# A change to a kernel

A Trainium2 kernel in Tile. Each change is traced through the code before it is run; then its result is given, and at the end why.

## The inputs

From the reference program:

~~~python
D_MODEL = 1024
BATCH = 1
SEQ = 1024
DEPTH = 1
DEC_BATCH = 8
DEC_SEQ = 1
PAST_LEN = 8192
PAGE_SIZE = 128
D_INNER_M = 2 * D_MODEL
P_M = 64
H_M = D_INNER_M // P_M
G_M = 4
HG_M = H_M // G_M
N_M = 128
CONV_M = D_INNER_M + 2 * G_M * N_M
H_G = 8
DK = 128
DV = 128
CONV_G = 2 * H_G * DK + H_G * DV
CONV_K = 4
CHUNK = 64
D_FF = ((8 * D_MODEL // 3 + 255) // 256) * 256
PLE_DIM = 256
DT_MIN = 0.001
DT_MAX = 0.1
EPS = 1e-6
IN_SIZES = (D_INNER_M, CONV_M, H_M, CONV_G, H_G * DV, H_G, H_G, 2 * D_MODEL)
N_IN = sum(IN_SIZES)
kernel_name = "hybrid_ssd_gdn_gated_merge_step"
_drawn_inputs = setup_inputs
def setup_inputs(seed: int = 0) -> dict:
    key = jax.random.key(seed)
    ks = iter(jax.random.split(key, 48))
    f32 = jnp.float32
    def nrm(shape, scale):
        return jax.random.normal(next(ks), shape, f32) * scale
    def gain(shape):
        return 1.0 + nrm(shape, 0.02)
    def dt_bias(shape):
        u = jax.random.uniform(next(ks), shape, f32)
        dt = jnp.exp(u * (math.log(DT_MAX) - math.log(DT_MIN)) + math.log(DT_MIN))
        return dt + jnp.log(-jnp.expm1(-dt))
    def a_log(shape):
        return jnp.log(jax.random.uniform(next(ks), shape, f32, 1.0, 16.0))
    L = DEPTH
    return {
        "x_prompt": nrm((BATCH, SEQ, D_MODEL), 1.0),
        "x_sample": nrm((DEC_BATCH, DEC_SEQ, D_MODEL), 1.0),
        "p_prompt": nrm((DEPTH, BATCH, SEQ, PLE_DIM), 1.0),
        "p_sample": nrm((DEPTH, DEC_BATCH, DEC_SEQ, PLE_DIM), 1.0),
        "state_ssm": nrm((DEPTH, DEC_BATCH, H_M, P_M, N_M), 0.1),
        "state_ssm_conv": nrm((DEPTH, DEC_BATCH, CONV_K - 1, CONV_M), 1.0),
        "state_gdn": nrm((DEPTH, DEC_BATCH, H_G, DK, DV), 0.1),
        "state_gdn_conv": nrm((DEPTH, DEC_BATCH, CONV_K - 1, CONV_G), 1.0),
        "norm_mix": gain((L, D_MODEL)),
        "w_in": nrm((L, D_MODEL, N_IN), D_MODEL ** -0.5),
        "ssm_conv_w": nrm((L, CONV_K, CONV_M), CONV_K ** -0.5),
        "ssm_conv_b": nrm((L, CONV_M), 0.01),
        "ssm_dt_bias": dt_bias((L, H_M)),
        "ssm_a_log": a_log((L, H_M)),
        "ssm_d": 1.0 + nrm((L, H_M), 0.1),
        "ssm_norm": gain((L, D_INNER_M)),
        "gdn_conv_w": nrm((L, CONV_K, CONV_G), CONV_K ** -0.5),
        "gdn_dt_bias": dt_bias((L, H_G)),
        "gdn_a_log": a_log((L, H_G)),
        "gdn_norm": gain((L, DV)),
        "w_branch_ssm": nrm((L, D_INNER_M, D_MODEL), D_INNER_M ** -0.5),
        "w_branch_gdn": nrm((L, H_G * DV, D_MODEL), (H_G * DV) ** -0.5),
        "w_out": nrm((L, D_MODEL, D_MODEL), D_MODEL ** -0.5),
        "norm_ffn": gain((L, D_MODEL)),
        "w_ffn_in": nrm((L, D_MODEL, 2 * D_FF), D_MODEL ** -0.5),
        "w_ffn_out": nrm((L, D_FF, D_MODEL), D_FF ** -0.5),
        "norm_pl": gain((L, D_MODEL)),
        "w_pl_gate": nrm((L, D_MODEL, D_MODEL), D_MODEL ** -0.5),
        "w_pl_proj": nrm((L, PLE_DIM, D_MODEL), PLE_DIM ** -0.5),
        "norm_final": gain((D_MODEL,)),
    }
def setup_inputs(seed=0):
    import zlib
    import numpy as np
    out = dict(_drawn_inputs(seed))
    spreads = {}
    factors = {'ssm_conv_b': 3.012,
     'ssm_norm': 5.667,
     'gdn_norm': 8.0,
     'norm_ffn': 4.778,
     'norm_pl': 8.0,
     'norm_final': 2.919}
    for name, (base, spread) in spreads.items():
        noise = np.random.default_rng([zlib.crc32(name.encode()), seed]).standard_normal(out[name].shape)
        drawn = base * np.exp(spread * noise) if base else spread * noise
        out[name] = __import__('jax').numpy.asarray(drawn.astype(out[name].dtype))
    for name, factor in factors.items():
        out[name] = (out[name] * factor).astype(out[name].dtype)
    return out
~~~

## The kernel

This version passes the check below. Parts that the changes do not touch are left out, as marked.

~~~python
from contextlib import ExitStack
import concourse.bass as bass
import concourse.tile as tile
from concourse import mybir
from concourse._compat import with_exitstack
from concourse.masks import make_identity
F32 = mybir.dt.float32
F32R = mybir.dt.float32r
AF = mybir.ActivationFunctionType
ALU = mybir.AluOpType
AX = mybir.AxisListType
PSUM = bass.MemoryType.PSUM
DRAM = bass.MemoryType.DRAM
P = 128
D = 1024
KD = 8
NP = 1024
NB = 8
NT = NP + NB
CHUNKS = ((0, 344), (344, 344), (688, 344))
PARTS = ((0, 384), (384, 384), (768, 264))
C = 128
NC = NP // C
EPS = 1e-6
# ... lines 25 to 42 left out
):
    nc = tc.nc
    V, S, G, TE = nc.vector, nc.scalar, nc.gpsimd, nc.tensor
    dma = nc.sync.dma_start
    w_in, w_branch_ssm, w_branch_gdn, w_out = w_in[0], w_branch_ssm[0], w_branch_gdn[0], w_out[0]
    w_ffn_in, w_ffn_out, w_pl_gate, w_pl_proj = w_ffn_in[0], w_ffn_out[0], w_pl_gate[0], w_pl_proj[0]
    cp = ctx.enter_context(tc.tile_pool(name="cp", bufs=1, reuse_waits="tile"))
    wp = ctx.enter_context(tc.tile_pool(name="wp", bufs=2, reuse_waits="tile"))
    slab = ctx.enter_context(tc.tile_pool(name="slab", bufs=1, reuse_waits="tile"))
    dr = ctx.enter_context(tc.tile_pool(name="dr", bufs=1, space=DRAM))
    pd = ctx.enter_context(tc.tile_pool(name="pd", bufs=3, space=PSUM))
    pt = ctx.enter_context(tc.tile_pool(name="pt", bufs=2, space=PSUM))
    py = ctx.enter_context(tc.tile_pool(name="py", bufs=2, space=PSUM))
    pz = ctx.enter_context(tc.tile_pool(name="pz", bufs=1, space=PSUM))
    def bc(ap, axis, shape):
        return ap.unsqueeze(axis).to_broadcast(shape)
    def mm(o, l, r, start=True, stop=True):
        TE.matmul(o, l, r, start=start, stop=stop)
    ident = cp.tile([P, P], F32, name="ident")
    make_identity(nc, ident)
    ones = cp.tile([P, P], F32, name="ones")
# ... lines 64 to 76 left out
    b_eps = bias_col(EPS, "b_eps")
    b_epsq = bias_col(128.0 * EPS, "b_epsq")
    gcols = cp.tile([P, 41], F32, name="gcols")
    cwm = cp.tile([P, 120], F32, name="cwm")
    cwg = cp.tile([P, 96], F32, name="cwg")
    G_MIX, G_FFN, G_PL, G_SSM, G_GDN = 0, 8, 16, 24, 40
    def const_cols(pool):
        r0 = pool.tile([41, P], F32, name="r0")
        for src, o, n in ((norm_mix, 0, 8), (norm_ffn, 8, 8), (norm_pl, 16, 8), (ssm_norm, 24, 16), (gdn_norm, 40, 1)):
            dma(r0[o : o + n, :], src[0].rearrange("(k p) -> k p", p=P))
        r1 = pool.tile([120, P], F32, name="r1")
# ... lines 88 to 90 left out
        r2 = pool.tile([96, P], F32, name="r2")
# ... lines 92 to 94 left out
            t = pt.tile([P, 512], F32, name="pt")
# ... lines 96 to 114 left out
    def dense(wt, acts, evac, chunks=CHUNKS):
        n = len(acts)
        for t0, tn in chunks:
            ps = pd.tile([P, 512], F32, name="pd")
            o = ps[:, :tn]
            for i, (ah, al) in enumerate(acts):
# ... lines 121 to 124 left out
                mm(o, wl, h, False, i == n - 1)
            evac(t0, tn, o)
    def hilo(h, l, src):
        S.copy(h, src)
        V.tensor_tensor(l, src, h.bitcast(F32), ALU.subtract)
# ... lines 130 to 134 left out
    G.memset(wsm, 0.0)
    with (
        tc.tile_pool(name="p0", bufs=1, side="right", reuse_waits="tile") as p0,
        tc.tile_pool(name="p0x", bufs=4, side="right", reuse_waits="tile") as p0x,
    ):
        gmix_bc = p0.tile([P, D], F32, name="gmix_bc")
        for tt in range(9):
            n = P if tt < 8 else NB
            xt = p0x.tile([P, D], F32, name="xt", bufs=9)
            dma(xt[:n], x_prompt[0, tt * P : tt * P + P, :] if tt < 8 else x_sample[:, 0, :])
            if tt == 0:
                dma(gmix_bc, norm_mix[0].partition_broadcast(P))
# ... lines 147 to 149 left out
            sq = p0x.tile([P, D], F32, name="sq")
            ss = p0x.tile([P, 1], F32, name="ss", bufs=9)
            S.activation(sq[:n], xt[:n], AF.Square, accum_out=ss[:n])
            sd = p0x.tile([P, 1], F32, name="sd", bufs=9)
            S.activation(sd[:n], ss[:n], AF.Sqrt, bias=b_eps[:n], scale=1.0 / D)
            rs = p0x.tile([P, 1], F32, name="rs", bufs=9)
            V.reciprocal(rs[:n], sd[:n])
            xn = p0x.tile([P, D], F32, name="xn")
            V.scalar_tensor_tensor(xn[:n], xt[:n], rs[:n], gmix_bc[:n], ALU.mult, ALU.mult)
            for q in range(2):
                t = pt.tile([P, 512], F32, name="pt")
                tv = t.rearrange("p (k c) -> p k c", k=4)
                for k in range(4):
                    kk = 4 * q + k
                    TE.transpose(tv[:, k, :n], xn[:n, kk * P : kk * P + P], ident[:n, :n])
# ... lines 165 to 170 left out
    acum_d = dr.tile([NR, NP], F32, name="acum_d")
    ea_d = dr.tile([NR, NP], F32, name="ea_d")
# ... lines 173 to 181 left out
    y_d = dr.tile([16, P, NP], F32, name="y_d")
    og_d = dr.tile([8, P, NP], F32, name="og_d")
# ... lines 184 to 186 left out
    kt_d = dr.tile([8, P, NP], F32, name="kt_d")
    vb_d = dr.tile([8, P, NC, P], F32, name="vb_d")
    bcd_d = dr.tile([2, 4, NB, P], F32, name="bcd_d")
    stA = ExitStack()
    ca_ = stA.enter_context(tc.tile_pool(name="ca_", bufs=1, reuse_waits="tile"))
# ... lines 192 to 198 left out
    dcol = ca_.tile([P, 16], F32, name="dcol")
    betab = ca_.tile([P, 8, 8], F32, name="betab")
    dtp = ca_.tile([P, 16, NB], F32, name="dtp")
    dcp = ca_.tile([P, 16, NB], F32, name="dcp")
    xdec = ca_.tile([P, 16, NB], F32, name="xdec")
    zdec = ca_.tile([P, 16, NB], F32, name="zdec")
    bdec = ca_.tile([P, 4, NB], F32, name="bdec")
    cdec = ca_.tile([P, 4, NB], F32, name="cdec")
    kqdec = ca_.tile([P, 8, 2, NB], F32, name="kqdec")
    vdec = ca_.tile([P, 8, NB], F32, name="vdec")
    fkb = ca_.tile([P, NC, 8], F32, name="fkb")
    fkg = ca_.tile([P, NC, 8], F32, name="fkg")
    ydec = [cp.tile([P, 4, NB], F32, name=f"ydec{g}") for g in range(4)]
    odec = cp.tile([P, 8, NB], F32, name="odec")
    pA = ExitStack()
    mgp = pA.enter_context(tc.tile_pool(name="mgp", bufs=2, reuse_waits="tile"))
    def raw_proj(col, dst):
        t = mgp.tile([P, NT], F32, name="mg")
        dense(load_w(w_in[:, col : col + P], 8), hacts, lambda t0, tn, o: S.copy(t[:, t0 : t0 + tn], o))
# ... lines 218 to 223 stand in the diff
        G.memset(bias, 0.0)
        G.memset(acol, 0.0)
        dma(bias[0:32], ssm_dt_bias.rearrange("o h -> h o"))
        dma(bias[R_A:NR], gdn_dt_bias.rearrange("o h -> h o"))
        dma(acol[0:32], ssm_a_log.rearrange("o h -> h o"))
        dma(acol[R_A:NR], gdn_a_log.rearrange("o h -> h o"))
        S.activation(acol, acol, AF.Exp)
        V.tensor_scalar(acol, acol, -1.0, None, ALU.mult)
# ... lines 232 to 234 left out
        def ev(t0, tn, o):
            S.activation(x1[:, t0 : t0 + tn], o[:NR], AF.Identity, bias=bias)
# ... lines 237 to 245 left out
        S.activation(ta, ta, AF.Exp, scale=-1.0)
        V.tensor_scalar(tb, ta, 2.0, None, ALU.add)
        V.reciprocal(tb, tb)
# ... lines 249 to 251 left out
        for k in (15, 13, 11, 9, 7, 5, 3):
            V.scalar_tensor_tensor(td, td, 1.0 / k, tb, ALU.add, ALU.mult)
        V.scalar_tensor_tensor(td, td, 1.0, ta, ALU.add, ALU.mult)
        V.tensor_scalar(x1, x1, 0.0, None, ALU.max)
        dtb = pr.tile([NR, NT], F32, name="dtb")
        V.scalar_tensor_tensor(dtb, td, 2.0, x1, ALU.mult, ALU.add)
# ... lines 258 to 263 left out
        for c in range(NC):
            V.tensor_tensor_scan(acum[:, c], one72, da[:, c * C : c * C + C], 0.0, ALU.mult, ALU.add)
        dma(acum_d.rearrange("r (c l) -> r c l", c=NC), acum)
        q1 = tb[:, :NP].rearrange("r (c l) -> r c l", c=NC)
        V.tensor_tensor(q1, acum[:, :, C - 1 : C].to_broadcast([NR, NC, C]), acum, ALU.subtract)
        S.activation(q1, q1, AF.Exp)
        ea = td[:, :NP]
# ... lines 271 to 274 left out
        S.activation(sm[:, 1], da[:, NP:NT], AF.Exp)
        V.tensor_copy(sm[:, 2], dtb[:, NP:NT])
        for j in range(3):
            dma(small_d[j].rearrange("(r c) -> r c", c=8), sm[:, j])
        dma(clast.rearrange("p r c -> p (r c)"), small_d[0].partition_broadcast(P))
        dma(decb.rearrange("p r c -> p (r c)"), small_d[1].partition_broadcast(P))
        dtb_bc = pr.tile([P, NR, 8], F32, name="dtb_bc")
        dma(dtb_bc.rearrange("p r c -> p (r c)"), small_d[2].partition_broadcast(P))
# ... lines 283 to 285 left out
        dma(d_bc, ssm_d[0].partition_broadcast(P))
        for hh in range(2):
            q = slice(64 * hh, 64 * hh + 64)
            V.tensor_copy(dcol[q], d_bc[q, hh::2])
            V.tensor_copy(dtp[q], dtb_bc[q, hh:32:2, :])
            V.tensor_copy(dcp[q], decb[q, hh:32:2, :])
        for src, dst in ((acum, colA), (dtb, colB), (q1, colQ)):
            for q in range(2):
                t = pt.tile([P, 512], F32, name="pt")
                tv = t[:, : 4 * NR].rearrange("p (c r) -> p c r", c=4)
                for c in range(4):
                    cc = 4 * q + c
                    a = src[:, cc] if src is not dtb else dtb[:, cc * C : cc * C + C]
                    TE.transpose(tv[:, c], a, ident[:NR, :NR])
                V.tensor_copy(dst[:, 4 * q : 4 * q + 4], tv)
# ... lines 301 to 309 stand in the diff
            self.name = name
            self.h = hist.tile([P, 24, 24], F32, name="h_" + name)
# ... lines 312 to 318 stand in the diff
                    TE.transpose(t[:, k * 24 : k * 24 + 24], st[:, k * P : k * P + P], ident[:24, :24])
                S.copy(self.h[:, 4 * q : 4 * q + 4], t[:, :96].rearrange("p (k s) -> p k s", k=4))
        def proj(self, t, col, out, dec):
            raw = conv.tile([P, RAWW], F32, name="raw")
            G.memset(raw[:, 0:3], 0.0)
            rd = raw[:, 3 + NP :].rearrange("p (b j) -> p b j", j=4)
            G.tensor_copy(rd[:, :, 0:3], self.h[:, t].rearrange("p (b j) -> p b j", j=3))
            def ev(t0, tn, o):
                n = min(tn, NP - t0)
                S.copy(raw[:, 3 + t0 : 3 + t0 + n], o[:, :n])
                if n < tn:
                    S.copy(rd[:, :, 3], o[:, n:])
            dense(load_w(w_in[:, col : col + P], 8), hacts, ev)
            G.tensor_copy(self.tail[:, t, 0:3], raw[:, NP : NP + 3])
            G.tensor_copy(self.tail[:, t, 3:].rearrange("p (b j) -> p b j", j=3), rd[:, :, 1:4])
            ca = conv.tile([P, CONVN], F32, name="ca", bufs=1)
            w = [self.cw[:, 24 * j + t : 24 * j + t + 1] for j in range(4)]
            if self.bias:
                V.tensor_scalar(ca, raw[:, 0:CONVN], w[0], self.cw[:, 96 + t : 97 + t], ALU.mult, ALU.add)
            else:
                V.tensor_scalar(ca, raw[:, 0:CONVN], w[0], None, ALU.mult)
            for j in range(1, 4):
                V.scalar_tensor_tensor(ca, raw[:, j : j + CONVN], w[j], ca, ALU.mult, ALU.add)
            S.activation(out, ca[:, :NP], AF.Silu)
            S.activation(dec, ca[:, 3 + NP :: 4], AF.Silu)
        def states(self, pool):
            for q in range(6):
# ... lines 346 to 357 stand in the diff
            S.activation(out[:, t0 : t0 + n], o[:, :n], func)
            if n < tn:
                S.activation(dec, o[:, n:], func)
        dense(load_w(w_in[:, col : col + P], 8), hacts, ev)
    with (
# ... lines 363 to 368 stand in the diff
            dma(kt_d[h], kq[:, 0])
            gdnc.proj(h, COL_Q + h * P, kq[:, 1], kqdec[:, h, 1])
            ss = g2.tile([P, 2, NC], F32, name="ss")
            for i in range(2):
                for q in range(2):
                    c4 = slice(4 * q, 4 * q + 4)
                    t = pt.tile([P, 512], F32, name="pt")
                    for c in range(4):
                        cs = (4 * q + c) * C
                        TE.transpose(t[:, c * C : c * C + C], kq[:, i, cs : cs + C], ident)
                    tv = t.rearrange("p (c d) -> p c d", c=4)
                    if i == 0:
                        ktok = g2.tile([P, 4, P], F32, name="ktok")
                        S.copy(ktok, tv)
                        dma(ktok_d[h, :, c4], ktok)
                    sq = g2.tile([P, 4, P], F32, name="sq")
                    S.activation(sq, tv, AF.Square)
                    V.tensor_reduce(ss[:, i, c4], sq, AX.X, ALU.add)
            v = g1.tile([P, NP], F32, name="vt")
            gdnc.proj(16 + h, COL_V + h * P, v, vdec[:, h])
            for q in range(2):
                c4 = slice(4 * q, 4 * q + 4)
                t = pt.tile([P, 512], F32, name="pt")
                for c in range(4):
                    cs = (4 * q + c) * C
                    TE.transpose(t[:, c * C : c * C + C], v[:, cs : cs + C], ident)
                vb = g2.tile([P, 4, P], F32, name="vb")
                V.tensor_tensor(
                    vb, t.rearrange("p (c d) -> p c d", c=4), bc(colB[:, c4, R_B + h], 2, [P, 4, P]), ALU.mult
                )
                dma(vb_d[h, :, c4], vb)
            S.activation(ss[:, 0], ss[:, 0], AF.Sqrt, bias=b_eps)
            S.activation(ss[:, 1], ss[:, 1], AF.Sqrt, bias=b_epsq, scale=128.0)
            V.reciprocal(ss, ss)
# ... lines 403 to 406 left out
            t = pt.tile([P, 512], F32, name="pt")
            TE.transpose(t[:16, :P], cols.rearrange("p i c -> p (i c)"), ident)
# ... lines 409 to 411 left out
            bb = g1.tile([P, 2, NC, C], F32, name="bb")
            dma(bb.rearrange("p i c l -> p (i c l)"), rk_d[h].rearrange("r l -> (r l)").partition_broadcast(P))
            gb = g2.tile([P, NC, C], F32, name="gb")
            dma(gb.rearrange("p c l -> p (c l)"), acum_d[R_A + h].partition_broadcast(P))
# ... lines 416 to 418 left out
            V.tensor_tensor(qn, qn, bb[:, 1], ALU.mult)
            V.tensor_tensor(qg, qg, qn, ALU.mult)
            dma(qg_d[h], qg)
            G.affine_select(
                gb, gb, pattern=[[0, NC], [1, C]], compare_op=ALU.is_ge, fill=-1e30, base=0, channel_multiplier=-1
            )
            G.affine_select(
                bb[:, 0], bb[:, 0], pattern=[[0, NC], [1, C]], compare_op=ALU.is_gt, fill=0.0, base=0,
                channel_multiplier=-1,
            )
            for c in range(NC):
                S.activation(gb[:, c], gb[:, c], AF.Exp, bias=ncolA[:, c, R_A + h : R_A + h + 1])
            at = g2.tile([P, NC, 2, C], F32, name="at")
            for q in range(4):
                t = py.tile([P, 512], F32, name="py")
                tv = t.rearrange("p (c i l) -> p c i l", c=2, i=2)
                for c in range(2):
                    cs = (2 * q + c) * C
                    mm(tv[:, c], kq[:, 0, cs : cs + C], kq[:, :, cs : cs + C])
                for c in range(2):
                    cc = 2 * q + c
                    V.scalar_tensor_tensor(
                        at[:, cc], tv[:, c], rkc[:, h, cc : cc + 1], bc(gb[:, cc], 1, [P, 2, C]), ALU.mult, ALU.mult
                    )
            V.tensor_tensor(at[:, :, 0], at[:, :, 0], bb[:, 0], ALU.mult)
            dma(at_d[h], at[:, :, 0])
            dma(qk_d[h], at[:, :, 1])
        def solve(b4):
            blk = g1.tile([P, 32, 32], F32, name="blk")
# ... lines 448 to 454 left out
            xs = g1.tile([P, 32, 32], F32, name="xs")
            tmp = g1.tile([P, 31, 31], F32, name="stmp")
            G.memset(xs, 0.0)
            G.memset(xs.rearrange("p c j -> p (c j)")[:, 0 : 1024 : 33], 1.0)
            for i in range(1, 32):
                V.tensor_tensor(
                    tmp[:, :i, :i], xs[:, :i, :i], bc(blk[:, :i, i], 1, [P, i, i]), ALU.mult
                )
                V.tensor_reduce(xs[:, :i, i], tmp[:, :i, :i], AX.X, ALU.add)
            dma(e_d[4 * b4 : 4 * b4 + 4].rearrange("h b c j i -> (h b c) j i"), xs)
            G.tensor_copy(blk, xs.rearrange("p c j -> p j c"))
            dma(dd_d[4 * b4 : 4 * b4 + 4].rearrange("h b c j i -> (h b c) j i"), blk)
# ... lines 467 to 479 stand in the diff
        tc.tile_pool(name="s1", bufs=1, reuse_waits="tile") as s1,
    ):
        def ssm_conv_group(g):
            Bt = sa.tile([P, NP], F32, name="Bt")
            ssmc.proj(16 + g, COL_B + g * P, Bt, bdec[:, g])
            Ct = sa.tile([P, NP], F32, name="Ct")
# ... lines 486 to 492 stand in the diff
        def ssd(g, Bt, Ct, X):
            st = None
            h0 = 8 * g
            for c in range(NC):
                cs = slice(c * C, c * C + C)
                ab = sw.tile([P, 8, C], F32, name="ab")
                dma(ab, acum_d[h0 : h0 + 8, cs].partition_broadcast(P))
                G.affine_select(
                    ab, ab, pattern=[[0, 8], [1, C]], compare_op=ALU.is_ge, fill=-1e30, base=0, channel_multiplier=-1
                )
                for h in range(8):
                    S.activation(ab[:, h], ab[:, h], AF.Exp, bias=ncolA[:, c, h0 + h : h0 + h + 1])
                t = pt.tile([P, 512], F32, name="pt")
                for i in range(4):
                    TE.transpose(t[:, i * P : i * P + P], X[i][:, cs], ident)
                tv = t.rearrange("p (h q) -> p h q", h=8)
                xdt = sw.tile([P, 8, 64], F32, name="xdt")
                V.tensor_tensor(xdt, tv, bc(colB[:, c, h0 : h0 + 8], 2, [P, 8, 64]), ALU.mult)
                xdd = sw.tile([P, 8, 64], F32, name="xdd")
                G.tensor_tensor(xdd, xdt, bc(colQ[:, c, h0 : h0 + 8], 2, [P, 8, 64]), ALU.mult)
                t = pt.tile([P, 512], F32, name="pt")
                mm(t[:, 0:C], Bt[:, cs], Ct[:, cs])
                TE.transpose(t[:, C : 2 * C], Bt[:, cs], ident)
                bt = sw.tile([P, C], F32, name="btok")
                S.copy(bt, t[:, C : 2 * C])
                V.tensor_tensor(ab, ab, bc(t[:, 0:C], 1, [P, 8, C]), ALU.mult)
                yd = py.tile([P, 512], F32, name="py")
                for h in range(8):
                    hh, i = h % 2, h // 2
                    mm(yd[64 * hh : 64 * hh + 64, i * C : i * C + C], xdt[:, h], ab[:, h])
                if c > 0:
                    yo = py.tile([P, 512], F32, name="py")
                    for i in range(4):
                        mm(yo[:, i * C : i * C + C], st[:, i * P : i * P + P], Ct[:, cs])
                    eb = sw.tile([P, 4, C], F32, name="eb")
                    for hh in range(2):
                        dma(eb[64 * hh : 64 * hh + 64], ea_d[h0 + hh : h0 + 8 : 2, cs].partition_broadcast(64))
# ... lines 530 to 536 stand in the diff
                    G.tensor_tensor(
                        sn.rearrange("p (h q) -> p h q", h=8), st.rearrange("p (h q) -> p h q", h=8),
                        bc(clast[:, h0 : h0 + 8, c], 2, [P, 8, 64]), ALU.mult,
                    )
                    V.tensor_tensor(sn, sn, ps, ALU.add)
                st = sn
                for i in range(4):
                    V.scalar_tensor_tensor(
                        X[i][:, cs], X[i][:, cs], dcol[:, 4 * g + i : 4 * g + i + 1],
                        yd[:, i * C : i * C + C], ALU.mult, ALU.add,
                    )
                    if c > 0:
                        G.tensor_tensor(X[i][:, cs], X[i][:, cs], eb[:, i], ALU.add)
# ... lines 550 to 556 stand in the diff
            sqs = s1.tile([P, NP], F32, name="sqs")
            for i in range(4):
                z = sa.tile([P, NP], F32, name="zt")
                gate_proj(COL_Z + (4 * g + i) * P, z, zdec[:, 4 * g + i], AF.Silu)
                V.tensor_tensor(X[i], X[i], z, ALU.mult)
                if i == 0:
                    S.activation(sqs, X[i], AF.Square)
                else:
                    S.activation(z, X[i], AF.Square)
                    G.tensor_tensor(sqs, sqs, z, ALU.add)
            t = pt.tile([P, 512], F32, name="pt")
            for c in range(NC):
                mm(t[:NC, :P], oneh[:, c], sqs[:, c * C : c * C + C], c == 0, c == NC - 1)
            rr = s1.tile([NC, P], F32, name="srr")
            S.activation(rr, t[:NC, :P], AF.Sqrt, bias=b_eps[:NC], scale=1.0 / 512)
            V.reciprocal(rr, rr)
            dma(rn_d[g], rr)
            rb = s1.tile([P, NP], F32, name="srb")
            dma(rb, rn_d[g].rearrange("c l -> (c l)").partition_broadcast(P))
            for i in range(4):
                V.scalar_tensor_tensor(X[i], X[i], gain(G_SSM, 4 * g + i), rb, ALU.mult, ALU.mult)
# ... lines 578 to 592 stand in the diff
    def load_split(dst, src, dec, k):
        t = mgp.tile([P, NT], F32, name="mg")
        dma(t[:, :NP], src)
        G.tensor_copy(t[:, NP:], dec)
        hilo(dst[:, 0, k], dst[:, 1, k], t)
    def load_y(q):
        yq = slab.tile([P, 2, 4, NT], F32R, name=f"y{q}", tag=f"sA{q % 2}")
        for k in range(4):
            load_split(yq, y_d[4 * q + k], ydec[q][:, k], k)
        return [(yq[:, 0, k], yq[:, 1, k]) for k in range(4)]
    def ssm_branch(q, acts):
        for f in range(8):
            def ev(t0, tn, o):
                a = acc[:, f, t0 : t0 + tn]
                if q == 0:
                    S.copy(a, o)
                else:
                    V.tensor_tensor(a, a, o, ALU.add)
            dense(load_w(w_branch_ssm[512 * q : 512 * q + 512, f * P : f * P + P], 4), acts, ev)
    with (
        tc.tile_pool(name="gr2", bufs=2, reuse_waits="tile") as r2,
        tc.tile_pool(name="gr1", bufs=1, reuse_waits="tile") as r1,
    ):
        EB = [r1.tile([P, 4, P], F32, name=f"EB{i}") for i in range(3)]
        DB = [r1.tile([P, 4, P], F32, name=f"DB{i}") for i in range(2)]
        MT = [r1.tile([P, 4, P], F32, name=f"MT{i}") for i in range(2)]
        for t in EB + DB + MT:
            G.memset(t, 0.0)
# ... lines 621 to 623 left out
        def unit(b4, c):
            hs = slice(4 * b4, 4 * b4 + 4)
            eb, db = EB[(2 * c + b4) % 3], DB[b4]
            def load(src, name):
                t = r2.tile([P, 4, P], F32, name=name, bufs=3 if name == "kg" else 2)
                dma(t, src[hs, :, c].rearrange("h p l -> p h l"))
                return t
            at = load(at_d, "at2")
            for b in range(4):
                r = slice(32 * b, 32 * b + 32)
                dma(eb[r, :, r], e_d[hs, b, c].rearrange("h j i -> j h i"))
                dma(db[r, :, r], dd_d[hs, b, c].rearrange("h j i -> j h i"))
                G.memset(at[r, :, r], 0.0)
            kg, qg, qk, vb = load(ktok_d, "kg"), load(qg_d, "qg2"), load(qk_d, "qk2"), load(vb_d, "vb2")
            kt = r2.tile([P, 4, C], F32, name="kt2")
            if c > 0:
                dma(kt, kt_d[hs, :, c * C : c * C + C].rearrange("h d l -> d h l"))
            G.tensor_tensor(kg, kg, bc(fkg[:, c, hs], 2, [P, 4, P]), ALU.mult)
            mt = MT[b4]
            t = quad(pt.tile([P, 512], F32, name="pt"))
# ... lines 644 to 649 stand in the diff
                src = eb if i0 == 32 else U
                t = quad(pt.tile([P, 512], F32, name="pt"))
# ... lines 652 to 657 stand in the diff
                for h in range(4):
                    mm(ks[:, h], kt[:, h], s[:, h])
# ... lines 660 to 670 stand in the diff
            s2 = r2.tile([P, 4, P], F32, name="gs", bufs=4)
            if c == 0:
                V.tensor_copy(s2, up)
            else:
# ... lines 675 to 680 stand in the diff
                    mm(po[:, h], qg[:, h], s[:, h], True, False)
                mm(po[:, h], qk[:, h], vn[:, h], c == 0, True)
            on = r2.tile([P, 4, P], F32, name="on")
            S.activation(on, po, AF.Square)
            so = r2.tile([P, 4], F32, name="oss")
            V.tensor_reduce(so, on, AX.X, ALU.add)
# ... lines 687 to 692 stand in the diff
            S.activation(on, t, AF.Copy, scale=gain(G_GDN, 0))
# ... lines 694 to 756 stand in the diff
            G.memset(t.bitcast(F32), 0.0)
        qkb = r1.tile([P, 8, NB], F32, name="qkb")
        def gdn_dec_start():
            kqv = kqdec.rearrange("p h i b -> p (h i) b")
            rs = norm_small(kqv, 16, 1, 1.0)
            V.tensor_tensor(kqv, kqv, rs, ALU.mult)
            V.tensor_scalar(kqdec[:, :, 1], kqdec[:, :, 1], 128.0 ** -0.5, None, ALU.mult)
            qkp = r1.tile([P, 8, NB], F32, name="qkp")
            V.tensor_tensor(qkp, kqdec[:, :, 0], kqdec[:, :, 1], ALU.mult)
            t = pt.tile([P, 512], F32, name="pt")
            mm(t[:, : 8 * NB], ones, qkp.rearrange("p h b -> p (h b)"))
            V.tensor_copy(qkb.rearrange("p h b -> p (h b)"), t[:, : 8 * NB])
        def gdn_dec(h):
# ... lines 770 to 776 stand in the diff
                    bb = 4 * q + b
                    mm(t[:, 2 * bb : 2 * bb + 2], s[:, b], kqdec[:, h, :, bb])
            y = r1.tile([P, 2, NB], F32, name="dy")
            V.tensor_tensor(
                y, t[:, : 2 * NB].rearrange("p (b i) -> p i b", i=2), bc(decg[:, h], 1, [P, 2, NB]), ALU.mult
            )
            de = r1.tile([P, NB], F32, name="dde")
            V.tensor_tensor(de, vdec[:, h], y[:, 0], ALU.subtract)
            V.tensor_tensor(de, de, betab[:, h], ALU.mult)
            V.tensor_tensor(y[:, 0], qkb[:, h], de, ALU.mult)
            V.tensor_tensor(odec[:, h], y[:, 0], y[:, 1], ALU.add)
            t = pt.tile([P, 512], F32, name="pt")
            TE.transpose(t[:NB, 0:P], kqdec[:, h, 0], ident)
            TE.transpose(t[:NB, P : 2 * P], de, ident)
            k3, d3 = kk[h % 2], dd[h % 2]
            for dst, src, lo in ((k3, t[:NB, 0:P], 64), (d3, t[:NB, P : 2 * P], 32)):
                S.copy(dst[0:8], src)
                S.copy(dst[96 - lo : 104 - lo], src)
                V.tensor_tensor(dst[lo : lo + 8], src, dst[0:8].bitcast(F32), ALU.subtract)
# ... lines 796 to 802 stand in the diff
                G.tensor_tensor(s, s, bc(decg[:, h, bs], 2, [P, 4, P]), ALU.mult)
                t = py.tile([P, 512], F32, name="py")
                mm(t, k3, vbd.rearrange("r b e -> r (b e)"))
                V.tensor_tensor(s, s, t.rearrange("p (b e) -> p b e", b=4), ALU.add)
                S.dma_start(o_gdn_s[0, bs, h].rearrange("b d e -> d b e"), s)
        def gdn_dec_end():
            rs = norm_small(odec, 8, 1, 1.0 / 128)
# ... lines 810 to 835 stand in the diff
    slb = ctx.enter_context(tc.tile_pool(name="slb", bufs=8, reuse_waits="tile"))
    b2 = ctx.enter_context(tc.tile_pool(name="b2", bufs=2, reuse_waits="tile"))
    def part_tile(name, dt=F32R):
        return slb.tile([P, 2, NT], dt, name=name, tag="parts")
    def load_o(dst, k):
        t = b2.tile([P, NT], F32, name="lt")
        dma(t[:, :NP], og_d[k])
        G.tensor_copy(t[:, NP:], odec[:, k])
# ... lines 844 to 852 left out
    for tt in range(9):
# ... lines 854 to 856 left out
        t = pt.tile([P, 512], F32, name="pt")
        for k in range(2):
            TE.transpose(t[:, k * P : k * P + n], pr_[:n, k * P : k * P + P], ident[:n, :n])
            ts = slice(tt * P, tt * P + n)
# ... lines 861 to 868 left out
    for f in range(8):
        pe_ = b2.tile([P, NT], F32, name="pe", tag="xf")
        dense(
            load_w(w_pl_proj[:, f * P : f * P + P], 2), pacts,
            lambda t0, tn, o: S.copy(pe_[:, t0 : t0 + tn], o),
        )
        dma(pe_d[f], pe_)
    def gain_split(dst, src, g):
        h, l = dst
        S.activation(h, src, AF.Copy, scale=g)
        V.scalar_tensor_tensor(l, src, g, h.bitcast(F32), ALU.mult, ALU.subtract)
    macts = []
    x2 = acc
    for f in range(8):
# ... lines 883 to 892 left out
        V.tensor_tensor(sg, sg, sm_, ALU.add)
# ... lines 894 to 897 left out
        fs = slice(f * P, f * P + P)
        dma(xf[:, 0:8], x_prompt[0, :, fs].rearrange("(t p) d -> p t d", p=P))
        dma(xf[:NB, 8], x_sample[:, 0, fs])
        for q in range(3):
            t = pt.tile([P, 512], F32, name="pt")
            n = 4 if q < 2 else 1
            w = P if q < 2 else NB
            for k in range(n):
                TE.transpose(t[:, k * P : k * P + w], xf[:w, 4 * q + k], ident[:w, :w])
            S.copy(x2[:, f, 512 * q : 512 * q + n * w], t[:, : n * w])
    h2acts, _ = half_slabs("h2")
    def normed(dst, g, f, sqs, rb, t0, tn):
        ts = slice(t0, t0 + tn)
# ... lines 911 to 914 left out
        sq = b2.tile([P, NT], F32, name="sqt", tag="lt")
        S.activation(sq[:, :tn], x2[:, f, ts], AF.Square)
        if f < 7:
            G.tensor_tensor(sqs[:, ts], sqs[:, ts], sq[:, :tn], ALU.add)
            return
        t = pt.tile([P, 512], F32, name="pt")
        mm(t[:, :tn], ones, sqs[:, ts], True, False)
        mm(t[:, :tn], ones, sq[:, :tn], False, True)
        S.activation(rb[:, ts], t[:, :tn], AF.Sqrt, bias=b_eps, scale=1.0 / D)
        V.reciprocal(rb[:, ts], rb[:, ts])
# ... lines 925 to 976 left out
    h3acts, _ = half_slabs("h3")
# ... lines 978 to 990 left out
    def final(tt):
# ... lines 992 to 996 left out
        for q in range(2):
            t = pt.tile([P, 512], F32, name="pt") if q == 0 else py.tile([P, 512], F32, name="py")
# ... lines 999 to 1001 left out
            sq = b2.tile([P, 512], F32, name="fsq", tag="sg")
# ... lines 1003 to 1055 left out
~~~

## The check

Each version is built for the chip and then run in the instruction-level simulator with its race detector on. The run must end, and the outputs must be finite and agree with the reference within bounds. A version can fail by a data race, a semaphore race, a deadlock, NaN or inf, wrong values, a read of memory that it has not written, or a refusal by the build. The simulator fills memory that was never written with NaN and refuses most reads of bytes that still belong to an earlier tile. Tile gives a tile its slot at its first write; tiles of one tag take their slots in the order in which the code first writes them, while other ready work may be reordered; a deadlock over slots is found when the kernel is built.

## Change 1, to the kernel above

~~~diff
--- before.py
+++ after.py
@@ -218,6 +218,9 @@
         dma(dst, t)
     def mgate(j):
         raw_proj(COL_M + j * P, sg_d[j])
+    pC = ExitStack()
+    hist = pC.enter_context(tc.tile_pool(name="hist", bufs=1, side="right", reuse_waits="tile"))
+    conv = pC.enter_context(tc.tile_pool(name="conv", bufs=2, side="right", reuse_waits="tile"))
     with tc.tile_pool(name="pr", bufs=1, side="right", reuse_waits="tile") as pr:
         bias = pr.tile([NR, 1], F32, name="rbias")
         acol = pr.tile([NR, 1], F32, name="racol")
@@ -301,9 +304,6 @@
         V.tensor_scalar(ncolA, colA, -1.0, None, ALU.mult)
         S.activation(colKB, colA[:, :, R_A:NR], AF.Exp)
         V.tensor_tensor(colKB, colKB, colB[:, :, R_B : R_B + 8], ALU.mult)
-    pC = ExitStack()
-    hist_g = pC.enter_context(tc.tile_pool(name="hist_g", bufs=1, reuse_waits="tile"))
-    conv = pC.enter_context(tc.tile_pool(name="conv", bufs=2, reuse_waits="tile"))
     class Branch:
         def __init__(self, hist, name, state, cw, has_bias, out_p, out_s):
             self.cw, self.bias, self.out_p, self.out_s = cw, has_bias, out_p, out_s
@@ -312,7 +312,7 @@
             self.tail = hist.tile([P, 24, 27], F32, name="t_" + name)
             src = state[0].rearrange("b j c -> (b j) c")
             for q in range(6):
-                st = conv.tile([24, 512], F32, name="cst")
+                st = conv.tile([24, 512], F32, name="cst", bufs=1)
                 dma(st, src[:, q * 512 : q * 512 + 512])
                 t = pt.tile([P, 512], F32, name="pt")
                 for k in range(4):
@@ -346,12 +346,11 @@
                 t = pt.tile([P, 512], F32, name="pt")
                 for k in range(4):
                     TE.transpose(t[:27, k * P : k * P + P], self.tail[:, 4 * q + k], ident)
-                st = pool.tile([27, 512], F32, name="cso", tag="cst")
+                st = pool.tile([27, 512], F32, name="cso", tag="cst", bufs=1)
                 S.copy(st, t[:27])
                 cs = slice(q * 512, q * 512 + 512)
                 dma(self.out_p[0, 0, :, cs], st[0:3])
                 dma(self.out_s[0].rearrange("b j c -> (b j) c")[:, cs], st[3:])
-    gdnc = Branch(hist_g, "g", state_gdn_conv, cwg, False, o_gdnc_p, o_gdnc_s)
     def gate_proj(col, out, dec, func):
         def ev(t0, tn, o):
             n = min(tn, NP - t0)
@@ -363,6 +362,7 @@
         tc.tile_pool(name="gk2", bufs=2, reuse_waits="tile") as g2,
         tc.tile_pool(name="gk1", bufs=1, reuse_waits="tile") as g1,
     ):
+        gdnc = Branch(g1, "g", state_gdn_conv, cwg, False, o_gdnc_p, o_gdnc_s)
         def gdn_keys(h):
             kq = g2.tile([P, 2, NP], F32, name="kq")
             gdnc.proj(8 + h, COL_K + h * P, kq[:, 0], kqdec[:, h, 0])
@@ -467,13 +467,74 @@
         for h in range(8):
             gdn_keys(h)
             if h == 1:
-                ssmc = Branch(hist_g, "m", state_ssm_conv, cwm, True, o_ssmc_p, o_ssmc_s)
+                ssmc = Branch(hist, "m", state_ssm_conv, cwm, True, o_ssmc_p, o_ssmc_s)
             if h == 5:
                 solve(0)
         solve(1)
+        gdnc.states(conv)
         rv = rkc.rearrange("p h c -> p c h")
         V.tensor_tensor(fkb, colKB, rv, ALU.mult)
         V.tensor_tensor(fkg, colQ[:, :, R_A:NR], rv, ALU.mult)
+    pD = ExitStack()
+    dp = pD.enter_context(tc.tile_pool(name="dp", bufs=1, reuse_waits="tile"))
+    def norm_small(t, n, group, scale):
+        sq = dp.tile([P, n, NB], F32, name=f"dsq{n}")
+        V.tensor_tensor(sq, t, t, ALU.mult)
+        ps = pt.tile([P, 512], F32, name="pt")
+        mm(ps[:, : n * NB], ones, sq.rearrange("p t b -> p (t b)"))
+        rs = dp.tile([P, n // group, NB], F32, name=f"drs{n}_{group}")
+        if group == 1:
+            S.activation(
+                rs, ps[:, : n * NB].rearrange("p (t b) -> p t b", b=NB), AF.Sqrt, bias=b_eps, scale=scale
+            )
+        else:
+            V.tensor_reduce(
+                rs, ps[:, : n * NB].rearrange("p (g t b) -> p g b t", t=group, b=NB), AX.X, ALU.add
+            )
+            S.activation(rs, rs, AF.Sqrt, bias=b_eps, scale=scale)
+        V.reciprocal(rs, rs)
+        return rs
+    xdtd = dp.tile([P, 16, NB], F32, name="xdtd")
+    def ssm_dec_start(g):
+        gs = slice(4 * g, 4 * g + 4)
+        V.tensor_tensor(xdtd[:, gs], xdec[:, gs], dtp[:, gs], ALU.mult)
+        t = pt.tile([P, 512], F32, name="pt")
+        for i, src in enumerate((bdec, cdec)):
+            TE.transpose(t[:NB, i * P : i * P + P], src[:, g], ident)
+        btd = dp.tile([NB, 2, P], F32, name="btd")
+        S.copy(btd.rearrange("b i n -> b (i n)"), t[:NB, : 2 * P])
+        S.dma_start(bcd_d[:, g].rearrange("i b n -> b i n"), btd)
+    bcs = {}
+    def ssm_dec(i):
+        g, half, pair = i // 8, (i // 4) % 2, 4 * (i // 8) + i % 4
+        bs = slice(4 * half, 4 * half + 4)
+        if i % 4 == 0:
+            for j in range(2):
+                bcs[j] = dp.tile([P, 4, P], F32, name=f"bc{j}")
+                S.dma_start(bcs[j], bcd_d[j, g, bs].partition_broadcast(P))
+        hp = slice(2 * pair, 2 * pair + 2)
+        s = dp.tile([P, 4, P], F32, name="sd", bufs=3)
+        S.dma_start(s, state_ssm[0, bs, hp].rearrange("b a q n -> (a q) b n"))
+        G.tensor_tensor(s, s, bc(dcp[:, pair, bs], 2, [P, 4, P]), ALU.mult)
+        for b in range(4):
+            bb = 4 * half + b
+            V.scalar_tensor_tensor(
+                s[:, b], bcs[0][:, b], xdtd[:, pair, bb : bb + 1], s[:, b], ALU.mult, ALU.add
+            )
+        S.dma_start(o_ssm_s[0, bs, hp].rearrange("b a q n -> (a q) b n"), s)
+        t = dp.tile([P, 4, P], F32, name="sdt")
+        G.tensor_tensor(t, s, bcs[1], ALU.mult)
+        V.tensor_reduce(ydec[g][:, i % 4, bs], t, AX.X, ALU.add)
+    def ssm_dec_end(g):
+        y, gs = ydec[g], slice(4 * g, 4 * g + 4)
+        t = dp.tile([P, 4, NB], F32, name="ydt")
+        V.tensor_tensor(t, xdec[:, gs], bc(dcol[:, gs], 2, [P, 4, NB]), ALU.mult)
+        V.tensor_tensor(y, y, t, ALU.add)
+        V.tensor_tensor(y, y, zdec[:, gs], ALU.mult)
+        rs = norm_small(y, 4, 4, 1.0 / 512)
+        V.tensor_tensor(y, y, rs.to_broadcast([P, 4, NB]), ALU.mult)
+        gc = gcols[:, G_SSM + 4 * g : G_SSM + 4 * g + 4]
+        V.tensor_tensor(y, y, bc(gc, 2, [P, 4, NB]), ALU.mult)
     with (
         tc.tile_pool(name="sa", bufs=2, reuse_waits="tile") as sa,
         tc.tile_pool(name="sw", bufs=2, reuse_waits="tile") as sw,
@@ -486,7 +547,7 @@
             ssmc.proj(20 + g, COL_C + g * P, Ct, cdec[:, g])
             X = []
             for i in range(4):
-                xt = sa.tile([P, NP], F32, name="Xt", bufs=6)
+                xt = sa.tile([P, NP], F32, name="Xt", bufs=5)
                 ssmc.proj(4 * g + i, COL_X + (4 * g + i) * P, xt, xdec[:, 4 * g + i])
                 X.append(xt)
             return Bt, Ct, X
@@ -530,7 +591,7 @@
                     V.tensor_tensor(eb, eb, yo.rearrange("p (i l) -> p i l", i=4), ALU.mult)
                 ps = pz.tile([P, 512], F32, name="pz")
                 mm(ps, bt, xdd.rearrange("p h q -> p (h q)"))
-                sn = sw.tile([P, 512], F32, name="st", bufs=3)
+                sn = sw.tile([P, 512], F32, name="st")
                 if c == 0:
                     S.copy(sn, ps)
                 else:
@@ -550,7 +611,7 @@
             t = pt.tile([P, 512], F32, name="pt")
             for i in range(4):
                 TE.transpose(t[:, i * P : i * P + P], st[:, i * P : i * P + P], ident)
-            so = s1.tile([P, 4, P], F32, name="so")
+            so = dp.tile([P, 4, P], F32, name="so", tag="sdt")
             S.copy(so.rearrange("p i n -> p (i n)"), t)
             dma(o_ssm_p[0, 0, h0 : h0 + 8].rearrange("(i a) q n -> (a q) i n", a=2), so)
         def ssm_gate(g, X):
@@ -578,15 +639,17 @@
                 dma(y_d[4 * g + i], X[i])
         for g in range(4):
             Bt, Ct, X = ssm_conv_group(g)
-            if g == 0:
-                gdnc.states(conv)
             if g == 3:
                 ssmc.states(conv)
+            ssm_dec_start(g)
             ssd(g, Bt, Ct, X)
             for j in range(3 * g, 3 * g + 3):
                 if j >= NM0:
                     mgate(j)
+            for i in range(8):
+                ssm_dec(8 * g + i)
             ssm_gate(g, X)
+            ssm_dec_end(g)
     pC.close()
     sx = ctx.enter_context(tc.tile_pool(name="sx", bufs=1, side="right", reuse_waits="tile"))
     acc = sx.tile([P, KD, NT], F32, name="acc")
@@ -644,6 +707,7 @@
             for h in range(4):
                 mm(t[:, h, 0:96], at[:, h], db[:, h, 0:96])
             S.copy(mt[:, :, 0:96], t[:, :, 0:96])
+            yield 1
             U = r2.tile([P, 4, P], F32, name="U", bufs=3)
             G.tensor_copy(U[:, :, 0:32], eb[:, :, 0:32])
             for i0 in (32, 64, 96):
@@ -652,6 +716,7 @@
                 for h in range(4):
                     mm(t[:, h, i0:], mt[:, h], src[:, h, i0:])
                 V.tensor_tensor(U[:, :, i0:], t[:, :, i0:], eb[:, :, i0:], ALU.add)
+                yield 1
             s = state[b4]
             if c > 0:
                 ks = quad(py.tile([P, 512], F32, name="py"))
@@ -660,11 +725,13 @@
                 r = r2.tile([P, 4, P], F32, name="res", tag="on")
                 V.tensor_tensor(r, ks, bc(fkb[:, c, hs], 2, [P, 4, P]), ALU.mult)
                 V.tensor_tensor(vb, vb, r, ALU.subtract)
+                yield 1
             vp = quad(py.tile([P, 512], F32, name="py"))
             for h in range(4):
                 mm(vp[:, h], U[:, h], vb[:, h])
             vn = r2.tile([P, 4, P], F32, name="vn")
             S.copy(vn, vp)
+            yield 1
             up = quad(py.tile([P, 512], F32, name="py"))
             for h in range(4):
                 mm(up[:, h], kg[:, h], vn[:, h])
@@ -675,6 +742,7 @@
                 G.tensor_tensor(s2, s, bc(clast[:, R_A + 4 * b4 : R_A + 4 * b4 + 4, c], 2, [P, 4, P]), ALU.mult)
                 V.tensor_tensor(s2, s2, up, ALU.add)
             state[b4] = s2
+            yield 1
             po = quad(pz.tile([P, 512], F32, name="pz"))
             for h in range(4):
                 if c > 0:
@@ -687,6 +755,7 @@
             S.activation(so, so, AF.Sqrt, bias=b_eps, scale=1.0 / 128)
             V.reciprocal(so, so)
             V.tensor_tensor(on, po, bc(so, 2, [P, 4, P]), ALU.mult)
+            yield 1
             t = quad(pt.tile([P, 512], F32, name="pt"))
             for h in range(4):
                 TE.transpose(t[:, h], on[:, h], ident)
@@ -694,63 +763,6 @@
             dma(og_d[hs, :, c * C : c * C + C].rearrange("h p l -> p h l"), on)
             if c == NC - 1:
                 dma(o_gdn_p[0, 0, hs].rearrange("h d e -> d h e"), s2)
-        def norm_small(t, n, group, scale):
-            sq = r1.tile([P, n, NB], F32, name=f"dsq{n}")
-            V.tensor_tensor(sq, t, t, ALU.mult)
-            ps = pt.tile([P, 512], F32, name="pt")
-            mm(ps[:, : n * NB], ones, sq.rearrange("p t b -> p (t b)"))
-            rs = r1.tile([P, n // group, NB], F32, name=f"drs{n}_{group}")
-            if group == 1:
-                S.activation(
-                    rs, ps[:, : n * NB].rearrange("p (t b) -> p t b", b=NB), AF.Sqrt, bias=b_eps, scale=scale
-                )
-            else:
-                V.tensor_reduce(
-                    rs, ps[:, : n * NB].rearrange("p (g t b) -> p g b t", t=group, b=NB), AX.X, ALU.add
-                )
-                S.activation(rs, rs, AF.Sqrt, bias=b_eps, scale=scale)
-            V.reciprocal(rs, rs)
-            return rs
-        xdtd = r1.tile([P, 16, NB], F32, name="xdtd")
-        V.tensor_tensor(xdtd, xdec, dtp, ALU.mult)
-        for i, src in enumerate((bdec, cdec)):
-            t = pt.tile([P, 512], F32, name="pt")
-            for g in range(4):
-                TE.transpose(t[:NB, g * P : g * P + P], src[:, g], ident)
-            btd = r2.tile([NB, 4, P], F32, name="btd", tag="sdt")
-            S.copy(btd.rearrange("b g n -> b (g n)"), t[:NB])
-            dma(bcd_d[i].rearrange("g b n -> b g n"), btd)
-        bcs = {}
-        def ssm_dec(i):
-            g, half, pair = i // 8, (i // 4) % 2, 4 * (i // 8) + i % 4
-            bs = slice(4 * half, 4 * half + 4)
-            if i % 4 == 0:
-                for j in range(2):
-                    bcs[j] = r1.tile([P, 4, P], F32, name=f"bc{j}")
-                    S.dma_start(bcs[j], bcd_d[j, g, bs].partition_broadcast(P))
-            hp = slice(2 * pair, 2 * pair + 2)
-            s = r2.tile([P, 4, P], F32, name="sd", bufs=3)
-            S.dma_start(s, state_ssm[0, bs, hp].rearrange("b a q n -> (a q) b n"))
-            G.tensor_tensor(s, s, bc(dcp[:, pair, bs], 2, [P, 4, P]), ALU.mult)
-            for b in range(4):
-                bb = 4 * half + b
-                V.scalar_tensor_tensor(
-                    s[:, b], bcs[0][:, b], xdtd[:, pair, bb : bb + 1], s[:, b], ALU.mult, ALU.add
-                )
-            S.dma_start(o_ssm_s[0, bs, hp].rearrange("b a q n -> (a q) b n"), s)
-            t = r2.tile([P, 4, P], F32, name="sdt")
-            G.tensor_tensor(t, s, bcs[1], ALU.mult)
-            V.tensor_reduce(ydec[g][:, i % 4, bs], t, AX.X, ALU.add)
-        def ssm_dec_end(g):
-            y, gs = ydec[g], slice(4 * g, 4 * g + 4)
-            t = r1.tile([P, 4, NB], F32, name="ydt")
-            V.tensor_tensor(t, xdec[:, gs], bc(dcol[:, gs], 2, [P, 4, NB]), ALU.mult)
-            V.tensor_tensor(y, y, t, ALU.add)
-            V.tensor_tensor(y, y, zdec[:, gs], ALU.mult)
-            rs = norm_small(y, 4, 4, 1.0 / 512)
-            V.tensor_tensor(y, y, rs.to_broadcast([P, 4, NB]), ALU.mult)
-            gc = gcols[:, G_SSM + 4 * g : G_SSM + 4 * g + 4]
-            V.tensor_tensor(y, y, bc(gc, 2, [P, 4, NB]), ALU.mult)
         kk = [r1.tile([72, P], F32R, name=f"kk{i}") for i in range(2)]
         dd = [r1.tile([72, P], F32R, name=f"dd{i}") for i in range(2)]
         for t in kk + dd:
@@ -770,7 +782,7 @@
             ss = []
             t = pt.tile([P, 512], F32, name="pt")
             for q in range(2):
-                s = r2.tile([P, 4, P], F32, name="sd", bufs=3)
+                s = dp.tile([P, 4, P], F32, name="sd", bufs=3)
                 ss.append(s)
                 S.dma_start(s, state_gdn[0, 4 * q : 4 * q + 4, h].rearrange("b d e -> d b e"))
                 for b in range(4):
@@ -796,7 +808,7 @@
             for q in range(2):
                 s = ss[q]
                 bs = slice(4 * q, 4 * q + 4)
-                vbd = r2.tile([72, 4, P], F32R, name="vbd", tag="sdt")
+                vbd = dp.tile([72, 4, P], F32R, name="vbd", tag="sdt")
                 V.tensor_tensor(
                     vbd, bc(d3.bitcast(F32), 1, [72, 4, P]), bc(m72[:, bs], 2, [72, 4, P]), ALU.mult
                 )
@@ -810,26 +822,28 @@
             V.tensor_tensor(odec, odec, rs, ALU.mult)
             V.tensor_scalar(odec, odec, gain(G_GDN, 0), None, ALU.mult)
         for c in range(NC):
-            unit(0, c)
-            unit(1, c)
+            pair = [unit(0, c), unit(1, c)]
+            while pair:
+                pair = [u for u in pair if next(u, 0)]
+            if c == 0:
+                gdn_dec_start()
+            elif c < 7:
+                gdn_dec(c - 1)
             if c < 4:
                 for i in range(2):
                     raw_proj(COL_G + (2 * c + i) * P, gate_d[2 * c + i])
                 mgate(12 + c)
-                for i in range(8):
-                    ssm_dec(8 * c + i)
-                ssm_dec_end(c)
             elif c < 7:
-                if c == 4:
-                    gdn_dec_start()
-                for h in range(3 * c - 12, min(3 * c - 9, 8)):
-                    gdn_dec(h)
                 if c == 4:
                     yacts = load_y(0)
                 ynext = load_y(c - 3)
                 ssm_branch(c - 4, yacts)
                 yacts = ynext
-        gdn_dec_end()
+            if c == 6:
+                gdn_dec(6)
+                gdn_dec(7)
+                gdn_dec_end()
+    pD.close()
     pA.close()
     stA.close()
     nrm = ctx.enter_context(tc.tile_pool(name="nrm", bufs=1, reuse_waits="tile"))
~~~

### Trace

1. The hunks, in order.
 - `pC`, `hist` and `conv` open before `pr`, with `side="right"`. The old left-side `hist_g` and `conv` go.
 - `cst` gets `bufs=1` in `Branch.__init__` and in `states`.
 - `gdnc` is built inside the gk block with its tiles in `g1`, `ssmc` takes `hist`, and `gdnc.states(conv)` moves to the end of that block.
 - A new left pool `dp` (`pD`) holds `norm_small` and the SSM decode functions. `ssm_dec_start(g)` now works per group.
 - `Xt` goes from 6 to 5 slots and `st` from 3 to 2. `so` moves to `dp` under tag `sdt`.
 - The decode calls move into the `g` loop.
 - `unit` becomes a generator, and the two units of a chunk are stepped in turn.
 - `sd` and `vbd` move to `dp`, `gdn_dec` is spread over c=1..6, and `pD.close()` is added.

2. Does the pool nesting stay a stack? On the right, `hist` and `conv` open, then `pr` opens and closes above them, and `pC.close()` runs before `sx` opens. On the left, `mgp` lies under gk2/gk1, which close. `dp` opens next, then sa/sw/s1 open and close, then gr2/gr1 open and close. `pD.close()` then comes before `pA.close()` and `stA.close()`. Both sides nest.

3. Space. In the gk phase the old history and conv pools held 2·4896 + 2·4236 + 4224 + 2·2048 = 26584 B. Now `hist` has 4896, `conv` 8472+4224+2048 = 14744 and `g1` gains 4896, giving 24536, which is less.
 In the SSM phase `dp` holds `dsq4` 128, `drs4_4` 32, `dsq16` 512, `drs16_1` 512, `dsq8` 256, `drs8_1` 256, `xdtd` 512, `btd` 1024, `bc0` and `bc1` 4096, `sd` 6144, `sdt` 2048 and `ydt` 128, in all 15648 B. The right side adds 19640, so 35288. Before, 26584 plus the dropped `Xt` 4096, `st` 2048 and `so` 2048 made 34776. Growth is 512 B. The full total needs left-out tiles, so it cannot be formed.
 In the `pr` phase 19640 B are new beside `pr`. Its tiles are roughly [NR, NT] rows of 4128 B each, while gk alone holds `kq` 16384, `at` 16384, `gb` 8192, `bb` 8192 and more beside the same right side. No overflow is shown.

4. `gdnc` lifetime. `self.h` and `self.tail` are in `g1`. `proj` runs for t = h, 8+h, 16+h over h=0..7, so all 24 tail slices are written before `gdnc.states(conv)` reads them, and that call sits inside the `with`. `ssmc` is built at h=1 in `hist`, which lives until `pC.close()`, and its `states` at g=3 follows the last `ssm_conv_group`. With one `cst` slot, each `dma(st, ...)` waits for the four transposes of the previous trip, and in `states` each `S.copy(st, t[:27])` waits for two output DMAs. Nothing earlier depends on a later `cst`. Closed.

5. Does every SSM decode read have a writer? For g=0, `ssm_conv_group(0)` writes `bdec[:,0]`, `cdec[:,0]` and `xdec[:,0:4]`. `ssm_dec_start(0)` then writes `xdtd[:,0:4]` and `bcd_d[:,0]` from `btd` [8,2,128] through `i b n -> b i n`, with matching shapes. `ssm_dec(0..7)` uses `pair` 0..3 in both halves: `4*(i//8)+i%4`. For g=3, i=24..31 gives `pair` 12..15, within `xdtd[:,12:16]`. `bcs` is refilled at i%4==0, so i=4 takes half 1. `dcp`, `dtp` and `dcol` are filled under `pr` and live in `ca_`. `zdec[:, 4g+i]` comes from `ssm_gate(g)`, called just before `ssm_dec_end(g)`. Each `ydec[g]` element is written (i%4, both halves) before the sum. `bcd_d` is a DRAM pool tile, so its store and the following loads are tracked. The Trainium skill warns that two DMAs through one engine are unordered. The tracked dependency supplies the semaphore wait here.

6. Reduced slots. `st` with two: at chunk c the new `sn` needs a slot while `st` of c-1 is read by `yo` and the G multiply. The tile of c-2 had its last reads in chunk c-1, so two slots suffice. At the group end, the transposes of the last `st` precede the next group's second `sn`. `Xt` with five: four live tiles of group g, and group g+1's second tile waits for X[0] of g, whose last use is `dma(y_d[...])`, already issued. No circular wait forms.

7. Tag `sdt` has one slot for `so`, `t` in `ssm_dec` and `vbd`. `so` ends with its store to `o_ssm_p`, and `ssm_dec` follows. Each `t` ends at its reduce. Each `vbd` ends at `mm(t, k3, ...)` before the next q. `sd` has three slots and `gdn_dec` holds two. The next call's second load waits for a store already earlier in program order.

8. Does stepping two units leave too few slots? At the first stage of c=1, `at2`, `qg2`, `qk2`, `vb2` and `kt2` each hold two tiles, exactly two slots, and `kg` has three. Tag `on`: `res` of both units, then `on` of both; `on` of unit 0 takes the slot of `res` 0, whose read `V.tensor_tensor(vb, vb, r, ...)` is a stage earlier. `vn` has two slots and two tiles, last read in the `po` stage. `U` has three. `gs` has four: two old, two new. `eb` indices at c=1 are 2 and 0, at c=7 they are 2 and 0; always distinct. `db` and `mt` go by `b4`.

9. PSUM across a `yield`: `t` is copied to `mt`, or added into `U`, before its yield. `ks`, `vp` and `up` are each consumed before theirs. `po` sits in the one-slot `pz`; its square and final multiply both precede the `yield 1`, so unit 1 gets the bank later without a cycle. Engine pairs on those banks stay dependency-tracked.

10. Does the tail of the generator run? After the last yield, `next(u, 0)` runs the transposes and stores, then returns 0 and drops the unit. At c=0 there is one yield fewer in both units, so they end together. `state[b4]` is read after several yields, but only its own unit writes it. The `pair` list is not the local `pair` of `ssm_dec`.

11. GDN decode: c=0 starts it, c=1..6 do heads 0..5, and c=6 adds 6, 7 and the end. All eight `odec` heads are written once, after `qkb` and the normalised `kqdec`. `load_y(0)` at c=4 reads `ydec` finished in the SSM loop, and the last `hacts` reader in this loop is at c=3, as the slab reuse needs. `norm_small` tags differ by n, so no size clash.

12. Weighing. The riskiest new accesses are the shared one-slot `pz` and two-slot `on` under interleaving, closed by the reads standing before each `yield 1`. The remaining doubt is the 512 B growth in the SSM phase. No fault follows from the printed lines, so the forecast is a pass.

Verdict before the run: it passes the check (chance of passing: 87 in 100).

### Result

The version passed the check.

## Why change 1 passed

A near version read memory that it had not written, or went out of bounds:

~~~text
RuntimeError: Attempt to read data for sbuf tensor odec_420 (id: 99) accessed memory that's partially uninitialized
~~~

From that version to this one:

~~~diff
--- before.py
+++ after.py
@@ -828,5 +828,5 @@
             if c == 0:
                 gdn_dec_start()
-            else:
+            elif c < 7:
                 gdn_dec(c - 1)
             if c < 4:
@@ -841,4 +841,5 @@
                 yacts = ynext
             if c == 6:
+                gdn_dec(6)
                 gdn_dec(7)
                 gdn_dec_end()
~~~

The decode heads now start at c=1 and their closing call stands inside the chunk loop, so the order of `gdn_dec_end()` against the eight `gdn_dec` calls can break. In the printed lines only `gdn_dec(h)` writes `odec[:, h]` before `gdn_dec_end`, which first reads the whole of `odec` through `norm_small(odec, 8, 1, 1.0 / 128)`.

In this version c=1..6 run heads 0 to 5 through `elif c < 7: gdn_dec(c - 1)`, and c=6 then runs `gdn_dec(6)`, `gdn_dec(7)` and `gdn_dec_end()`. All eight slices are written before the read.

In the near version the branch was `else:`, so head 6 was left to c=7, while the `if c == 6` block ran only `gdn_dec(7)` before `gdn_dec_end()`. At that point slice 6 of `odec` had no writer in code order. Its run reports a read of `odec_420` that is "partially uninitialized", which fits seven of eight slices written; the message names the tensor, so slice 6 comes from the code. `gdn_dec(6)` in the c=6 block is the line that closes it; `elif c < 7` keeps head 6 from running again at c=7, after the end. The rule, that bytes need a write before a read such as this one of `odec`, rests on what is stated with the check and is shown by the message.

On a chip. No chip run of this version is shown, and a pass in the simulator leaves that open.

The trace in hindsight. Step 11 decided it: heads 0 to 5 in c=1..6, then 6 and 7 before the end, eight slices written once. That is exactly what the near version lacked. Step 12 put the greatest risk in `pz` and tag `on` instead, though step 11 had closed the `odec` order.

No conclusion proved false, but two reasons on tag `on` were wrong. In step 8 the read of `res` stands three stages before the write of `on`, not one. In step 12 the reads before each `yield 1` do not cover `on`: its transposes and `dma(og_d[...], on)` come after the last yield, and the slot is safe because they precede the next chunk's `res` in code order. Recounts agree: `dp` 15648 B, growth 512 B, seven yields at c=0 and eight later, `eb` indices 2 and 0 at c=1 and c=7.

Step 3's `pr` comparison and its raw and `ca` sizes, and step 11's slab reuse by `hacts`, rest on left-out lines; the pass settles that the build found room and no slot deadlock.

To carry over. When per-head calls are spread over loop trips and the closing call moves inside the loop, list which trip writes each slice and check that every slice precedes the call that reads the whole tile.
